# A change to a kernel

A Trainium2 kernel in raw Bass. Each change is traced through the code before it is run; then its result is given, and at the end why.

## The inputs

From the reference program:

~~~python
D_MODEL = 1024
BATCH = 1
SEQ = 2048
DEPTH = 1
CTX_LEN = 256
GRID_W = 64
D_MIX = D_MODEL
HEAD_DIM = 64
D_POOL = D_MIX // 4
D_RWKV = (D_MIX - D_POOL) // 2
D_HGRN = D_MIX - D_POOL - D_RWKV
POOL_WINDOWS = (2, 4, 8, 16)
N_POOL_GROUPS = len(POOL_WINDOWS)
POOL_GROUP = D_POOL // N_POOL_GROUPS
H_RWKV = D_RWKV // HEAD_DIM
H_HGRN = D_HGRN // HEAD_DIM
LORA_W = 64
LORA_A = 64
N_DIR = 2
HGRN_CHUNK = 32
D_RWKV_IN = 3 * D_RWKV + N_DIR * (LORA_W + LORA_A)
D_IN = D_POOL + D_RWKV_IN + 2 * D_HGRN + N_DIR * D_HGRN + D_MIX
ALPHA = float((2 * DEPTH) ** 0.25)
BETA = float((8 * DEPTH) ** -0.25)
LN_EPS = 1e-5
GN_EPS = 64e-5
RMS_EPS = 1e-6
DEPTH_2 = 2
INNER = D_MODEL
A_WIDTH = INNER // 2
B_WIDTH = INNER - A_WIDTH
B_HEADS = B_WIDTH // HEAD_DIM
B_KV_HEADS = B_HEADS // 4
KV_WIDTH = B_KV_HEADS * HEAD_DIM
CONV_WIDTH = 31
Q_BLOCK = 128
ROPE_THETA = 10000.0
C_WIDTH = INNER // 2
C_GROUPS = 4
C_GROUP_DIM = C_WIDTH // C_GROUPS
D_WIDTH = INNER - C_WIDTH
NA_ROWS = 8
def setup_inputs(seed=0):
    out = dict(first_inputs(seed))
    for name, value in second_inputs(seed + 1).items():
        if name != "x":
            out[name + "_2"] = value
    return out
def setup_inputs(seed=0):
    import zlib
    import numpy as np
    out = dict(_drawn_inputs(seed))
    spreads = {}
    factors = {'ctx': 3.826,
     'c_ctx': 3.764,
     'mod_b': 3.835,
     'pool_scale': 4.452,
     'rwkv_w_up': 3.406,
     'rwkv_a0': 8.0,
     'rwkv_gn_g': 7.727,
     'rwkv_gn_b': 8.0,
     'hgrn_norm_g': 7.279,
     'ln_b': 2.872,
     'ctx_2': 4.484,
     'ab_b_ada_2': 8.0,
     'ab_norm_g_2': 8.0,
     'ab_conv_b_2': 8.0,
     'ab_ln_g_2': 8.0,
     'ab_ln_b_2': 8.0,
     'ab_q_norm_g_2': 8.0,
     'ab_k_norm_g_2': 8.0,
     'cd_b_ada_2': 8.0,
     'cd_norm_g_2': 6.981,
     'cd_rpb_2': 8.0}
    for name, (base, spread) in spreads.items():
        noise = np.random.default_rng([zlib.crc32(name.encode()), seed]).standard_normal(out[name].shape)
        drawn = base * np.exp(spread * noise) if base else spread * noise
        out[name] = jnp.asarray(drawn.astype(out[name].dtype))
    for name, factor in factors.items():
        out[name] = (out[name] * factor).astype(out[name].dtype)
    return out
~~~

## The kernel

This version passes the check below. Parts that the changes do not touch are left out, as marked.

~~~python
from contextlib import ExitStack
import numpy as np
import concourse.bass as bass
from concourse import mybir
from concourse.alu_op_type import AluOpType as ALU
F32 = mybir.dt.float32
F32R = mybir.dt.float32r
ACT = mybir.ActivationFunctionType
AX = mybir.AxisListType.X
ds = bass.ds
P = 128
D = 1024
# ... lines 13 to 15 left out
T = SEQ + CTX
NT = 512
HD = 64
# ... lines 19 to 21 left out
        self.nc, self.ctx, self.name, self.all_sems = nc, ctx, name, []
# ... lines 23 to 26 left out
    def sb(self, name, shape, dt=F32):
        return self.ctx.enter_context(self.nc.sbuf_tensor(f"{self.name}_{name}", list(shape), dt))
    def banks(self, n):
        return [self.ctx.enter_context(self.nc.psum_tensor(f"{self.name}_bank{i}", [P, NT], F32)) for i in range(n)]
    def sem(self, name):
        self.all_sems.append(self.nc.alloc_semaphore(f"{self.name}_{name}"))
        return self.all_sems[-1]
# ... lines 34 to 37 left out
        self.eng, self.sem, self.done, self.base, self.n = eng, sem, 0, 0, 0
    def body(self, i, per):
        self.per, self.base, self.n = per, self.done + i * per, 0
# ... lines 41 to 117 left out
    W = 2 * P
# ... lines 119 to 125 left out
    CHUNKS = chunks_lat + [(SEQ, CTX)]
# ... lines 127 to 163 left out
        s.sem(x) for x in ("arrays_ready", "stored", "bon_ready", "bon_full", "bon_sum", "bon_out"))
# ... lines 165 to 461 left out
def norm_project(nc, name, x_lat, x_ctx, mod, gain, w, out, groups, ident, eps, later=(), conv=None, rwkv=None):
# ... lines 463 to 468 left out
    CHUNKS = [(c * NT, NT) for c in range(SEQ // NT)] + [(SEQ, CTX)]
    with ExitStack() as ctx:
# ... lines 471 to 498 left out
        with ExitStack() as ctx1:
# ... lines 500 to 504 left out
            idn = s1.sb("idn", [P, P])
# ... lines 506 to 519 left out
            ps = [ctx1.enter_context(nc.psum_tensor(f"{name}n_tr{u}", [P, KT, P], F32)) for u in range(2)]
            if later:
# ... lines 522 to 527 left out
                mp = [ctx1.enter_context(nc.psum_tensor(f"{name}n_mod{u}", [P, NT], F32)) for u in range(2)]
# ... lines 529 to 823 left out
        if conv:
            conv_w, conv_b, conv_out = conv
            K, R, HALF = conv_w.shape[0], conv_w.shape[0] // 2, SEQ // 2
            PARTS = [[(0, HALF, 0, HALF + R, R, 0)], [(HALF, HALF, HALF - R, SEQ, 0, 0), (SEQ, CTX, SEQ, CTX, R, HALF + 2 * R)]]
            SPAN = [HALF, HALF + 2 * R + CTX]
# ... lines 829 to 836 left out
            wt, cb = s.sb("wt", [P, 4, K]), s.sb("cb", [P, 4])
# ... lines 838 to 842 left out
        with nc.Block() as block:
# ... lines 844 to 892 left out
            def _(pe):
                for n in range(EARLY, M):
                    pe.wait_ge(w_split, n + 1)
                    for c, (t0, cnt) in chunks(n):
                        if uses(n, c):
                            pe.wait_ge(b_free[c], uses(n, c))
                        for k in range(KT):
                            mm = split_product(nc, ps[c][:, 0:cnt], [a[:, k, :] for a in w_part[n % 2]], [a[:, k, t0:t0 + cnt] for a in hT],
                                               k == 0, k == KT - 1)
                        mm.then_inc(b_full[c], 1)
            def copy_out(eng, copy, n, mine):
                if n >= EARLY + 2:
                    eng.wait_ge(o_out[n % 2], (n - EARLY) // 2 * 16)
                for c, (t0, cnt) in chunks(n):
                    if c in mine:
                        eng.wait_ge(b_full[c], uses(n, c) + 1)
                        copy(o[n % 2][:, t0:t0 + cnt], ps[c][:, 0:cnt]).then_inc(b_free[c], 1)
            @block.vector
            def _(dve):
                def convolve(i):
# ... lines 913 to 916 left out
                    for lo, hi in PADS[half]:
                        pads[0] += 1
                        nc.vector.memset(u[:, lo:hi], 0.0).then_inc(padded, 1)
# ... lines 920 to 929 left out
                    for k in range(K):
                        src, dst = u[:, k:k + SPAN[half]], (cz if k % 2 else y)[:, 0:SPAN[half]]
# ... lines 932 to 965 left out
            def _(act):
# ... lines 967 to 971 left out
                def cast_weights(n):
# ... lines 973 to 975 left out
                    nc.scalar.copy(w_part[n % 2][0][:], w_sb[n % 2][:]).then_inc(w_high, 1)
# ... lines 977 to 1001 left out
def out_project(nc, name, yT, zT, w, parts, kind, gain, bias):
    a = ALPHA if kind == "ln" else 1.0
    tiles = [(x_in, n, out, token0 + n * P, g) for g, (x_in, _, out, count, token0) in enumerate(parts) for n in range(count)]
    N = len(tiles)
    with ExitStack() as ctx:
# ... lines 1007 to 1018 left out
        st = [s.sb(f"st{u}", [P, 2, 6]) for u in range(2)]
# ... lines 1020 to 1035 left out
        with nc.Block() as block:
            @block.sync
            def _(sp):
# ... lines 1039 to 1053 left out
                for row, dst in rows:
                    sp.dma_start(dst[:], row.partition_broadcast(P)).then_inc(rows_in, 16)
# ... lines 1056 to 1064 left out
            def _(act):
# ... lines 1066 to 1069 left out
                for k in range(KT):
                    act.wait_ge(w_full[k], 16)
                    nc.scalar.copy(w_part[0][:, k, :], w_sb[:, k, :]).then_inc(w_high, 1)
# ... lines 1073 to 1086 left out
            def _(pe):
                def products(u, k):
                    for h in range(2):
                        mm = split_product(nc, ps[2 * u + h][:], [a[:, k, :] for a in m_part[u]],
                                           [a[:, k, h * NT:(h + 1) * NT] for a in w_part], k == 0, k == KT - 1)
                    return mm
                for u in range(2):
                    pe.wait_ge(m_split, u + 1)
                    for k in range(KT):
                        if u == 0:
                            pe.wait_ge(w_split, k + 1)
                        mm = products(u, k)
                    mm.then_inc(y_full, 1)
                with pe.Fori(0, N // 2 - 1) as i:
                    for u in range(2):
                        pe.wait_ge(m_split, i * 2 + u + 3)
                        pe.wait_ge(res_ready, i * 2 + u + 1)
                        for k in range(KT):
                            mm = products(u, k)
                        mm.then_inc(y_full, 1)
# ... lines 1107 to 1118 left out
            def _(dve):
# ... lines 1120 to 1125 left out
                def finish(t):
# ... lines 1127 to 1135 left out
                    dst = o if kind == "plain" else r
# ... lines 1137 to 1172 left out
class Pooling:
    ROWS, W = SEQ // HD, HD
# ... lines 1175 to 1240 left out
    def beside(self, act, n):
        pass
D_R = 384
MT_R = D_R // P
CH = T // P
DECAY = 0.6065306597126334
def step_of(d, c):
    nl, ncx = SEQ // P, CTX // P
    if d == 0:
        return c - nl if c >= nl else c + ncx
    return ncx - 1 - (c - nl) if c >= nl else ncx + nl - 1 - c
def rwkv_scan(nc, R, E, masks, levels, eye, ident, YR):
    C = HD
    NG = MT_R
    NU = 2 * NG
    NCX, NLT = CTX // P, SEQ // P
# ... lines 1257 to 1316 stand in the diff
                            m, d = divmod(u, 2)
# ... lines 1318 to 1324 stand in the diff
                            for d in range(2):
                                tok = k * (2 * P) + (b - 2) * P if d == 0 else k * (-2 * P) + (NS - 1 - b) * P
                                sp.dma_start(YR[d, g * P:(g + 1) * P, tok:tok + P], Y[g][:, d, :, :].rearrange("p c t -> p (c t)")).then_inc(y_out[g], 16)
                scan(step)
                for g in range(NG):
                    sp.wait_ge(y_out[g], 32 * (NLT + 1))
            @block.gpsimd
            def _(pool):
                for g in range(NG):
                    nc.gpsimd.memset(S[0][g][:], 0.0).then_inc(zeroed, 1)
                pool.wait_ge(const_in, 16 * 5)
# ... lines 1336 to 1342 stand in the diff
                    nc.gpsimd.tensor_tensor(x[:, X_I, :].rearrange("p (c t) -> p c t", c=2), ey[:].rearrange("p (c t) -> p c t", c=2),
                                            ends.unsqueeze(2).broadcast_to([P, 2, C]), ALU.mult)
# ... lines 1345 to 1364 stand in the diff
                    nxt = after(k, b)
                    if nxt:
                        fronts(*nxt)
                fronts(0, 0)
                scan(step)
            @block.tensor
            def _(pe):
                pe.wait_ge(const_in, 16 * 5)
# ... lines 1373 to 1443 stand in the diff
                        else:
                            nxt = after(k, b)
                            made = nxt[0] * (2 * NU) + (nxt[1] + 1) * NU if nxt else NS * NU
                            pe.wait_ge(m4_done, made)
                        for u in range(2):
                            for cp, h in LANES:
                                t = CHUNKS[cp]
                                mm(gram[HEADS[h], cp, u * P:u * P + HD], tk[t, K_KA, u, HEADS[h]], tk[t, K_V, u, HEADS[h]], stop=False)
                            for cp, h in LANES:
                                t = CHUNKS[cp]
                                last = mm(gram[HEADS[h], cp, u * P:u * P + HD], tk[t, K_BE, u, HEADS[h]], x12[t, u, h, 1, :], start=False)
                            for cp, h in LANES:
                                t = CHUNKS[cp]
                                mm(gram[HEADS[h], cp, u * P + HD:(u + 1) * P], tk[t, K_V, u, HEADS[h]], tk[t, K_KR, u, HEADS[h]], stop=False)
                            for cp, h in LANES:
                                t = CHUNKS[cp]
                                last = mm(gram[HEADS[h], cp, u * P + HD:(u + 1) * P], x12[t, u, h, 1, :], tk[t, K_AR, u, HEADS[h]], start=False)
                    else:
                        n = 0 if w == "f" else 1
                        pe.wait_ge(evac[g], done + 12 + n)
                        for u in range(2):
# ... lines 1465 to 1525 stand in the diff
                    elif w in "fs":
                        n = 0 if w == "f" else 1
                        dve.wait_ge(prod[g], made + 14 + n)
                        if n == 0:
# ... lines 1530 to 1545 stand in the diff
    NLT, NCX = SEQ // P, CTX // P
    HU = HALF // P
    PHASES = [(m, d) for m in range(MT_R) for d in range(2)]
    NP = len(PHASES)
    WALK = [sorted(range(CH), key=lambda c: step_of(d, c)) for d in range(2)]
    NU = NP * CH
    ORDER = ((0, 1), (1, 0))
    LEAD, NK = 3, 5
    PAIRS = LV // 2
    MC = 2 * PAIRS * HD
    REGIONS = (slice(0, HALF), slice(HALF, SEQ), slice(SEQ, T))
    BLOCKS = [T >> (j + 1) for j in range(LV - 1)]
    STARTS = [sum(BLOCKS[:j]) for j in range(LV)]
    with ExitStack() as ctx:
        s = Scope(nc, ctx, "hg")
        q, v = [s.sb(f"q{u}", [P, SEQ]) for u in range(2)], [s.sb(f"v{u}", [P, T]) for u in range(2)]
# ... lines 1562 to 1565 left out
        LVL = [s.sb(f"lv{u}", [P, LV, HALF]) for u in range(2)]
        mk, idn = s.sb("mk", [P, 2, MC]), s.sb("idn", [P, P])
        ones = s.sb("ones", [P, P])
        KI = [s.sb(f"KI{u}", [P, 3, P]) for u in range(NK)]
        PR = [s.sb(f"P{u}", [P, 2, MC]) for u in range(2)]
        S = [s.sb(f"S{u}", [P, HD]) for u in range(6)]
        Y = [s.sb(f"Y{u}", [P, HALF]) for u in range(2)]
        sc = [ctx.enter_context(nc.psum_tensor(f"hg_sc{u}", [P, 2, NT], F32)) for u in range(2)]
        yb = ctx.enter_context(nc.psum_tensor("hg_yb", [P, 2, NT], F32))
        tb = [ctx.enter_context(nc.psum_tensor(f"hg_tb{u}", [P, NT], F32)) for u in range(2)]
# ... lines 1576 to 1611 left out
        with nc.Block() as block:
            @block.sync
            def _(sp):
# ... lines 1615 to 1629 left out
                sp.dma_start(mk[:], masks).then_inc(const_in, 16)
                sp.dma_start(idn[:], ident).then_inc(const_in, 16)
                sp.dma_start(ones[:], head_ones).then_inc(const_in, 16)
                load_z(1)
                for p, (m, d) in enumerate(PHASES):
# ... lines 1635 to 1638 left out
                    for w, t0 in enumerate(runs(d) if d else ()):
                        sp.wait_ge(y_added, m * NLT + (w + 1) * HU)
                        sp.dma_start(YH[m * P:(m + 1) * P, t0:t0 + HALF], Y[t0 // HALF][:]).then_inc(y_out[t0 // HALF], 16)
# ... lines 1642 to 1679 left out
            def _(act):
# ... lines 1681 to 1695 left out
                def level(p, w, j):
# ... lines 1697 to 1707 left out
                    nc.scalar.copy(early, keys).then_inc(k_level[w], 1)
                    act.wait_ge(q_step[w], (LV + 1) * p + j + 1)
                    nc.scalar.copy(late, asks).then_inc(q_level[w], 1)
                def turned(g):
                    if g >= NK:
                        act.wait_ge(sc_prod, g - NK + 1)
                        act.wait_ge(y_prod, latents(g - NK + 1))
                    act.wait_ge(t_prod, g + 1)
                    nc.scalar.copy(KI[g % NK][:].rearrange("p a t -> p (a t)"), tb[g % 2][:, 0:3 * P]).then_inc(t_evac, 1)
                def keep(g):
# ... lines 1718 to 1723 left out
                    nc.scalar.copy(Y[w][:, t:t + P].rearrange("p (a t) -> p a t", a=2), yb[:, :, 0:HD]).then_inc(y_kept, 1)
# ... lines 1725 to 1751 left out
            def _(dve):
# ... lines 1753 to 1779 left out
                def state(g, i):
                    p, n, m, d, c = unit(g)
                    at = 2 * c + ORDER[d][i]
                    dve.wait_ge(sc_prod, g + 1)
                    kv = sc[g % 2][:, ORDER[d][i], MC:MC + HD]
                    new = S[(2 * g + i + 1) % 6]
# ... lines 1786 to 1811 left out
                def add_same(p, w):
# ... lines 1813 to 1815 left out
                    nc.vector.tensor_tensor(Y[w][:], Y[w][:], k[p % 2][:, w * HALF:(w + 1) * HALF], ALU.add).then_inc(same_added, 1)
# ... lines 1817 to 1853 left out
            def _(pe):
                def turn(g):
# ... lines 1856 to 1866 left out
                    for a in range(2):
                        chunk = slice(c * P + a * HD, c * P + (a + 1) * HD)
                        for x in range(2):
                            last = nc.tensor.matmul(tb[g % 2][x * HD:(x + 1) * HD, (1 + a) * P:(2 + a) * P], v[m % 2][:, chunk], idn[:], start=True, stop=True)
                    last.then_inc(t_prod, 1)
                def front(g):
                    p, n, m, d, c = unit(g)
                    pe.wait_ge(t_evac, g + 1)
                    if g >= 2:
                        pe.wait_ge(states, 2 * (g - 1))
                        pe.wait_ge(pr_ready, latents(g - 1))
                    for a in range(2):
                        for h in range(2):
                            ra, rh = slice(a * HD, (a + 1) * HD), slice(h * HD, (h + 1) * HD)
                            last = nc.tensor.matmul(sc[g % 2][rh, a, MC:MC + HD], KI[g % NK][ra, 0, rh], KI[g % NK][ra, 1 + a, rh], start=True, stop=True)
                    if c < NLT:
                        w = (n - NCX) // HU
                        if (n - NCX) % HU == 0:
                            pe.wait_ge(q_level[w], LV * (p + 1))
                            pe.wait_ge(k_level[w], LV * (p + 1))
                        for j in range(LV):
                            for h in range(2):
                                for a in range(2):
                                    rh = slice(h * HD, (h + 1) * HD)
                                    t = (c * P + a * HD) % HALF
                                    tl = slice(t, t + HD)
                                    last = nc.tensor.matmul(sc[g % 2][side(a, j), h, spot(a, j)], LVL[w][rh, j, tl], LVL[w][rh, j, tl], start=True, stop=True)
                    last.then_inc(sc_prod, 1)
# ... lines 1895 to 1910 left out
                def back(g):
                    p, n, m, d, c = unit(g)
                    pe.wait_ge(pr_ready, latents(g + 1))
                    for i in range(PAIRS):
                        for a in range(2):
                            for h in range(2):
                                rh = slice(h * HD, (h + 1) * HD)
                                last = nc.tensor.matmul(yb[rh, a, 0:HD], KI[g % NK][:, 1 + a, rh], PR[g % 2][:, h, spot(a, 2 * i)],
                                                        start=False, stop=(i + 1 == PAIRS))
                    last.then_inc(y_prod, 1)
                def same(p, i):
# ... lines 1922 to 1927 left out
                    for h in range(2):
                        rh = slice(h * HD, (h + 1) * HD)
                        last = nc.tensor.matmul(yb[rh, i % 2, :], ones[:, rh], k[p % 2][:, i * NT:(i + 1) * NT], start=True, stop=True)
# ... lines 1931 to 1947 left out
def head_norm(nc, name, items, mean_ones, gather, spread, rope=None, before=None, later=None):
    with ExitStack() as ctx:
        s = Scope(nc, ctx, name)
        WMAX = max(it["w"] for it in items)
        NI, SLOTS, W, NG = len(items), 3, SEQ // 8, 8
# ... lines 1953 to 1969 left out
        bank = [banks[0:4], banks[4:8]]
        first = before[0](nc, ctx, *before[1], banks[4:8])
        MC = 384
# ... lines 1973 to 1982 left out
        sums, means, centered, squared, gathered, root, inverse = (
            s.sem(n) for n in ("sums", "means", "centered", "squared", "gathered", "root", "inverse"))
        spreaded, scaled, normed, turned, rotated, partial = (s.sem(n) for n in ("spread", "scaled", "normed", "turned", "rotated", "partial"))
# ... lines 1986 to 1995 left out
                def load(n):
                    it, u = items[n], n % SLOTS
                    if n >= SLOTS:
                        sp.wait_ge(stored[u], 16 * (n // SLOTS))
                    for dst, key in ((a, "a"), (b, "b"), (p, "plus")):
                        if it[key] is not None:
                            sp.dma_start(dst[u][:, 0:it["w"]], it[key]).then_inc(a_in[u], 16)
# ... lines 2003 to 2183 left out
    CHUNKS = [(c * NT, NT) for c in range(4)] + [(SEQ, CTX)]
# ... lines 2185 to 2296 left out
    def load(self, sp, h, q_src, k_src):
        sp.wait_ge(self.raw_used, h)
        for r in range(2):
            sp.dma_start(self.raw_q[r * HD:(r + 1) * HD, :], q_src).then_inc(self.raw_full, 16)
            sp.dma_start(self.raw_k[r * HD:(r + 1) * HD, :], k_src).then_inc(self.raw_full, 16)
# ... lines 2302 to 2316 left out
def attention(nc, QK, VT, ident, tops, yT, row0):
    NK = T // P
# ... lines 2319 to 2357 left out
        idn, one = s.sb("idn", [P, P]), s.sb("one", [P, HD])
# ... lines 2359 to 2723 left out
def fourier(nc, PT, w, dft_c, dft_l, yT):
# ... lines 2725 to 2729 left out
    ORDER = [BANKS, BANKS, BANKS, sorted(BANKS, key=lambda b: b[0])]
# ... lines 2731 to 2866 left out
def neighbours(nc, QKV, rpb, one_hot, ident, yT, row0):
    NH, QT, ROW = 8, SEQ // P, 64
    R, NDC, NDD = 8, 31, 16
# ... lines 2870 to 2872 left out
    def window(j):
        lo = min(max(2 * j - 4, 0), SEQ // ROW - R)
        inner = 2 <= j < QT - 2
        return lo, R + inner, lo - 2 * j + R - 1, inner
    with ExitStack() as ctx:
# ... lines 2878 to 2880 left out
        idn = s.sb("idn", [P, P])
# ... lines 2882 to 2901 left out
        ta, tb = (ctx.enter_context(nc.psum_tensor(f"na_t{n}", [P, NT], F32)) for n in "ab")
# ... lines 2903 to 2911 left out
        def slots(j):
            lo, rows, _, _ = window(j)
# ... lines 2914 to 2918 left out
        with nc.Block() as block:
            @block.sync
            def _(sp):
# ... lines 2922 to 2930 left out
                sp.dma_start(idn[:], ident).then_inc(idn_in, 16)
# ... lines 2932 to 2939 left out
            def _(pe):
                def scores(n):
                    p, j = STEPS[n]
                    lo, rows, _, _ = window(j)
# ... lines 2944 to 2994 left out
                nc.tensor.transpose(ta[0:64, 0:P], raw[:], idn[:]).then_inc(raw_turned, 1)
# ... lines 2996 to 3024 left out
            def _(dve):
                def add(n):
                    p, j = STEPS[n]
                    lo, rows, d0, inner = window(j)
# ... lines 3029 to 3034 left out
                def maxima(n):
# ... lines 3036 to 3038 left out
                    if window(j)[3]:
                        rows[0] += 1
                        row = sw[n % 2][:, :, NT:NKEY]
                        nc.vector.tensor_tensor(row, row, bi[:, 2 * p:2 * p + 2, R, :], ALU.add).then_inc(row_added, 1)
# ... lines 3043 to 3048 left out
                def inverse(n):
# ... lines 3050 to 3054 left out
                    nc.vector.tensor_copy(rep[:], rs[:].rearrange("p (h o) -> p h o", o=1).broadcast_to([P, 2, HD])).then_inc(rep_ready, 1)
# ... lines 3056 to 3069 left out
                nc.vector.memset(tb[:], 0.0).then_inc(zeroed, 1)
# ... lines 3071 to 3084 left out
                nc.vector.tensor_copy(bi[:], bt[:, :, 3:3 + R + 1, :]).then_inc(inner_ready, 1)
                dve.wait_ge(inner_ready, 1)
                nc.vector.memset(bi[0:64, :, R, :], MASK / SC).then_inc(masked, 1)
# ... lines 3088 to 3106 left out
            def _(act):
                def keep_ctx(n):
# ... lines 3109 to 3112 left out
                    nc.scalar.copy(sw[n % 2][:, :, NT:w + CTX], win[:, 1, :, 0:w + CTX - NT]).then_inc(ctx_out, 1)
# ... lines 3114 to 3122 left out
                def take(n, h):
# ... lines 3124 to 3127 left out
                    nc.scalar.copy(pt[n % 2][:, h, 4:4 + w, :].rearrange("p a b -> p (a b)"), tb[:, 0:w * P]).then_inc(tb_out, 1)
                def keep_values(p, t):
# ... lines 3130 to 3133 left out
                    nc.scalar.copy(v[p % 2][:, g[0]:g[-1] + 1, :].rearrange("p a b -> p (a b)"), ta[:, 0:len(g) * P]).then_inc(v_ready, 1)
# ... lines 3135 to 3161 left out
def program(nc, a, out):
# ... lines 3163 to 3167 left out
    R, E = scratch("rwkv_chunks", (CH, MT_R, 2, P, 5, P)), scratch("rwkv_ends", (P, 6, 2 * CH))
# ... lines 3169 to 3209 left out
def constants():
# ... lines 3211 to 3218 left out
            c["head_spread"][16 * j + h, j, h * HD:(h + 1) * HD] = 1
    t = np.arange(HD)
    c["inv_count"] = np.zeros((P, 2, HD), f)
    for g, win in enumerate((2, 4, 8, 16)):
        left = win // 2
        n = np.minimum(t + win - 1 - left, HD - 1) + 1 - np.maximum(t - left, 0)
        c["inv_count"][g % 2 * HD:(g % 2 + 1) * HD, g // 2] = 1.0 / n
    m = np.ones((2, T), f)
    m[0, 0::HD], m[1, HD - 1::HD] = 0, 0
    c["seg_64"] = np.broadcast_to(m, (P, 2, T)).copy()
    s, t = np.arange(P)[:, None], np.arange(P)[None]
    lv = np.zeros((P, 2, 7, P), f)
    for d in range(2):
        for j in range(7):
            b = 2 ** j
            late_t, late_s = t % (2 * b) >= b, s % (2 * b) >= b
            lv[:, d, j] = (s // (2 * b) == t // (2 * b)) & ((late_t & ~late_s) if d == 0 else (~late_t & late_s))
# ... lines 3236 to 3248 stand in the diff
    ang = np.concatenate([(tok // 64).astype(f)[:, None] * inv, (tok % 64).astype(f)[:, None] * inv], -1).astype(f)
    c["rope_cos"], c["rope_sin"] = (np.tile(np.repeat(fn(ang).T, 2, axis=0), (2, 1)).astype(f) for fn in (np.cos, np.sin))
    c["rope_swap"] = np.zeros((P, P), f)
    for i in range(0, P, 2):
        c["rope_swap"][i + 1, i], c["rope_swap"][i, i + 1] = -1.0, 1.0
    n = np.arange(P)
    a = 2 * np.pi * (np.outer(n, n) % P) / P
    c["dft_c"] = np.stack([np.cos(a), np.sin(a)], 1).astype(f)
    m = np.arange(256)[:, None]
    c["dft_l"] = np.zeros((P, 2, 8, 2, 256), f)
    for r in range(8):
        a = 2 * np.pi * ((m * (8 * np.arange(256)[None] + r)) % SEQ) / SEQ
        for j, v in enumerate((np.cos(a), -np.sin(a))):
            c["dft_l"][:, :, r, j] = v.reshape(2, P, 256).transpose(1, 0, 2)
    c["one_hot"] = np.zeros((64, 64, P), f)
    for wq in range(64):
# ... lines 3265 to 3289 left out
~~~

## The check

Each version is built for the chip and then run in the instruction-level simulator with its race detector on. The run must end, and the outputs must be finite and agree with the reference within bounds. A version can fail by a data race, a semaphore race, a deadlock, NaN or inf, wrong values, a read of memory that it has not written, or a refusal by the build. The simulator fills memory that was never written with NaN and refuses most reads of bytes that still belong to an earlier tile.

## Change 1, to the kernel above

~~~diff
--- before.py
+++ after.py
@@ -1257,60 +1257,79 @@
     NS = NCX + NLT
     LV = 6
     X_I, X_AL, X_RH, X_BE, X_KA, X_V = range(6)
-    K_AL, K_BE, K_KA, K_V, K_A, K_AR, K_KL, K_KR, K_AT, K_LB, K_Z, K_W0 = 0, 1, 2, 3, 4, 5, 6, 7, 8, 9, 15, 16
+    K_AL, K_BE, K_KA, K_V, K_A, K_AR, K_KL, K_KR, K_S0, K_AT, K_Z, K_W0 = 0, 1, 2, 3, 4, 5, 6, 7, 8, 9, 10, 11
     HEADS = [slice(h * HD, (h + 1) * HD) for h in range(2)]
     CHUNKS = [slice(c * C, (c + 1) * C) for c in range(2)]
     LANES = [(cp, h) for h in range(2) for cp in range(2)]
     PHASES = [(w, b) for b in range(1, LV) for w in "zn"] + [("x", 0), ("p", 0), ("f", 0), ("s", 0)]
-    AHEAD = {1: 0, 3: 1, 5: 2, 7: 3, 9: 4, 10: 5}
+    AHEAD = {0: 0, 2: 1, 4: 2, 6: 3, 8: 4, 9: 5}
     PRODS, EVACS = 15, 14
     with ExitStack() as ctx:
         s = Scope(nc, ctx, "rsc")
         X = [[s.sb(f"X{b}{u}", [P, 6, P]) for u in range(NU)] for b in range(2)]
         XE = [s.sb(f"XE{b}", [P, 2, P]) for b in range(2)]
-        TK = [[s.sb(f"TK{b}{g}", [P, 17, 2, P]) for g in range(NG)] for b in range(2)]
+        TK = [[s.sb(f"TK{b}{g}", [P, 12, 2, P]) for g in range(NG)] for b in range(2)]
         W = [[s.sb(f"W{b}{g}", [P, 2, 2, P]) for g in range(NG)] for b in range(2)]
         X12 = [s.sb(f"X12{g}", [P, 2, 2, 2, HD]) for g in range(NG)]
         PQ = [s.sb(f"PQ{g}", [P, 2, 2, 2, HD]) for g in range(NG)]
         GY = [s.sb(f"GY{g}", [P, 2, 2, 2, HD]) for g in range(NG)]
         Y = [s.sb(f"Y{g}", [P, 2, 2, HD]) for g in range(NG)]
         S = [[s.sb(f"S{a}{g}", [P, 2, HD]) for g in range(NG)] for a in range(2)]
-        mk = s.sb("mk", [P, 2, 5, C])
-        lv = s.sb("lv", [P, 2, LV, P])
+        mk = s.sb("mk", [P, 2, 6, C])
+        lv = s.sb("lv", [P, LV, 2, 2, P])
         ey = s.sb("ey", [P, P])
         idn = s.sb("idn", [P, P])
         e = s.sb("e", [P, NU, 2 * CH])
         gram = ctx.enter_context(nc.psum_tensor("rsc_gram", [P, 2, NT], F32))
-        pq = ctx.enter_context(nc.psum_tensor("rsc_pq", [P, 2, NT], F32))
-        db = [ctx.enter_context(nc.psum_tensor(f"rsc_db{g}", [P, NT], F32)) for g in range(NG)]
-        tb = ctx.enter_context(nc.psum_tensor("rsc_tb", [P, 4, P], F32))
+        db = [ctx.enter_context(nc.psum_tensor(f"rsc_db{g}", [P, 2, NT], F32)) for g in range(NG)]
         const_in, zeroed = s.sem("const_in"), s.sem("zeroed")
         x_in = [s.sems(f"x_in{b}", NU) for b in range(2)]
-        xe_ready, tl_full, tl_done, gram_full, m4_done, lb_part, lb_ready = (
-            s.sem(n) for n in ("xe_ready", "tl_full", "tl_done", "gram_full", "m4_done", "lb_part", "lb_ready"))
+        xe_ready, tl_full, tl_done, gram_full, m4_done, start_ready = (
+            s.sem(n) for n in ("xe_ready", "tl_full", "tl_done", "gram_full", "m4_done", "start_ready"))
         prod, evac, gy_done, y_out = (s.sems(n, NG) for n in ("prod", "evac", "gy_done", "y_out"))
         def scan(step):
             for n in range(NS):
                 step(n // 2, n % 2, n >= NCX)
         def after(k, b):
             return None if k == NLT // 2 and b == 1 else ((k, 1) if b == 0 else (k + 1, 0))
-        def walk(k, b, emit, phase, front):
+        def walk(k, b, emit, phase, turned, grams):
             nxt = after(k, b)
             for i, (w, lev) in enumerate(PHASES):
                 for g in range(NG):
                     phase(k, b, emit, w, lev, g)
+                    if nxt and i in AHEAD and g == 0:
+                        turned(*nxt, AHEAD[i])
                 if nxt and i in AHEAD:
-                    front(*nxt, AHEAD[i])
+                    grams(*nxt, AHEAD[i])
+        def other(t):
+            return slice(C, P) if t.start == 0 else slice(0, C)
+        def rows_of(u, t):
+            return t if u == 0 else other(t)
+        def alpha_rho(x, h, u, cp):
+            flat = x[HEADS[h], :, :].rearrange("p a t -> p (a t)")
+            if u % 2 == 0:
+                return x[HEADS[h], X_AL:X_RH + 1, CHUNKS[cp]]
+            if cp == 0:
+                return flat[:, X_AL * P + C:X_AL * P + 3 * C].rearrange("p (a t) -> p a t", a=2)
+            return flat[:, X_AL * P:X_AL * P + 6 * C].rearrange("p (a t) -> p a t", a=2)[:, :, 0:C]
         with nc.Block() as block:
             @block.sync
             def _(sp):
+                def load(b, u, src):
+                    x = X[b][u]
+                    if u % 2 == 0:
+                        sp.dma_start(x[:, X_AL:, :], src).then_inc(x_in[b][u], 16)
+                        return
+                    sp.dma_start(x[:, X_RH:, :], src[:, 1:, :]).then_inc(x_in[b][u], 16)
+                    for t in CHUNKS:
+                        sp.dma_start(x[:, X_AL, other(t)], src[:, 0, t]).then_inc(x_in[b][u], 16)
                 for dst, src in ((mk, masks), (lv, levels), (ey, eye), (idn, ident), (e, E)):
                     sp.dma_start(dst[:], src).then_inc(const_in, 16)
                 for b in range(2):
                     for u in range(NU):
                         m, d = divmod(u, 2)
                         c = NLT + b if d == 0 else NS - 1 - b
-                        sp.dma_start(X[b][u][:, X_AL:, :], R[c, m, d]).then_inc(x_in[b][u], 16)
+                        load(b, u, R[c, m, d])
                 def step(k, b, emit):
                     if k < NLT // 2:
                         for u in range(NU):
@@ -1318,7 +1337,7 @@
                             c = k * 2 + b if d == 0 else k * -2 + (NLT - 1 - b)
                             if d == 0:
                                 sp.wait_ge(evac[m], k * (2 * EVACS) + (b * EVACS + 12))
-                            sp.dma_start(X[b][u][:, X_AL:, :], R[c, m, d]).then_inc(x_in[b][u], 16)
+                            load(b, u, R[c, m, d])
                     if emit:
                         for g in range(NG):
                             sp.wait_ge(evac[g], k * (2 * EVACS) + (b + 1) * EVACS)
@@ -1336,7 +1355,7 @@
                 def scaled(k, b, u):
                     f = k * (2 * NU) + (b * NU + u)
                     x = X[b][u]
-                    pool.wait_ge(x_in[b][u], k * 16 + 16)
+                    pool.wait_ge(x_in[b][u], (k + 1) * (16 if u % 2 == 0 else 48))
                     if f >= 2:
                         pool.wait_ge(tl_full, f - 1)
                     ends = e[:, u, k * 4 + 2 * b:k * 4 + 2 * b + 2]
@@ -1345,20 +1364,17 @@
                     nc.gpsimd.tensor_tensor(XE[u % 2][:].rearrange("p a (c t) -> p a c t", c=2),
                                             x[:, X_BE:X_KA + 1, :].rearrange("p a (c t) -> p a c t", c=2),
                                             ends.unsqueeze(1).unsqueeze(3).broadcast_to([P, 2, 2, C]), ALU.mult).then_inc(xe_ready, 1)
-                def levels_of(k, b, u):
+                def start_of(k, b, u):
                     g, d, f = u // 2, u % 2, k * (2 * NU) + (b * NU + u)
                     pool.wait_ge(m4_done, f + 1)
                     tk = TK[b][g]
-                    nc.gpsimd.tensor_tensor(tk[:, K_LB:K_LB + LV, d, :], tk[:, K_A:K_A + 1, d, :].broadcast_to([P, LV, P]), lv[:, d, :, :],
-                                            ALU.mult).then_inc(lb_part, 1)
-                    pool.wait_ge(lb_part, f + 1)
-                    nc.gpsimd.tensor_tensor(W[b][g][:, d, :, :], tk[:, K_AT:K_LB + 1, d, :], ey[:].unsqueeze(1).broadcast_to([P, 2, P]),
-                                            ALU.add).then_inc(lb_ready, 1)
+                    nc.gpsimd.tensor_tensor(W[b][g][:, d, :, :], tk[:, K_S0:K_AT + 1, d, :], ey[:].unsqueeze(1).broadcast_to([P, 2, P]),
+                                            ALU.add).then_inc(start_ready, 1)
                 def fronts(k, b):
                     scaled(k, b, 0)
                     scaled(k, b, 1)
                     for u in range(NU):
-                        levels_of(k, b, u)
+                        start_of(k, b, u)
                         if u + 2 < NU:
                             scaled(k, b, u + 2)
                 def step(k, b, emit):
@@ -1373,71 +1389,73 @@
                 pe.wait_ge(zeroed, NG)
                 def mm(out, l, r, start=True, stop=True):
                     return nc.tensor.matmul(out, l, r, start=start, stop=stop)
-                def front(k, b, u):
+                def turned(k, b, u):
                     f = k * (2 * NU) + (b * NU + u)
                     x = X[b][u]
-                    begun = f > 0
                     pe.wait_ge(xe_ready, f + 1)
-                    if begun:
-                        pe.wait_ge(tl_done, f)
+                    if f:
+                        pe.wait_ge(m4_done, f)
                     for j, src in enumerate((x[:, X_AL, :], XE[u % 2][:, 0, :], XE[u % 2][:, 1, :], x[:, X_V, :])):
-                        t = nc.tensor.transpose(tb[:, j, :], src, idn[:])
+                        t = nc.tensor.transpose(gram[:, 0, j * P:(j + 1) * P], src, idn[:])
                     t.then_inc(tl_full, 1)
-                    if begun:
-                        pe.wait_ge(m4_done, f)
+                def grams(k, b, u):
+                    f = k * (2 * NU) + (b * NU + u)
+                    x = X[b][u]
+                    pe.wait_ge(tl_done, f + 1)
                     for a, at in ((X_BE, 0), (X_KA, 2 * C)):
                         for cp, h in LANES:
-                            mm(gram[CHUNKS[cp], h, at:at + 2 * C], x[HEADS[h], a, CHUNKS[cp]], x[HEADS[h], X_AL:X_RH + 1, CHUNKS[cp]])
+                            mm(gram[CHUNKS[cp], h, at:at + 2 * C], x[HEADS[h], a, CHUNKS[cp]], alpha_rho(x, h, u, cp))
                     for cp, h in LANES:
-                        last = mm(gram[CHUNKS[cp], h, 4 * C:5 * C], x[HEADS[h], X_AL, CHUNKS[cp]], x[HEADS[h], X_BE, CHUNKS[cp]])
+                        mm(gram[CHUNKS[cp], h, 5 * C:6 * C], x[HEADS[h], X_AL, rows_of(u % 2, CHUNKS[cp])], x[HEADS[h], X_BE, CHUNKS[cp]])
+                    for cp, h in LANES:
+                        last = mm(gram[rows_of(u % 2, CHUNKS[cp]), h, 4 * C:5 * C], x[HEADS[h], X_BE, CHUNKS[cp]], x[HEADS[h], X_AL, rows_of(u % 2, CHUNKS[cp])])
                     last.then_inc(gram_full, 1)
                 def phase(k, b, emit, w, lev, g):
                     tk, wt, d = TK[b][g], W[b][g], db[g]
+                    flat = d[:].rearrange("p b t -> p (b t)")
                     done = k * (2 * EVACS) + b * EVACS
                     if w == "z":
                         if lev == 1:
                             if g == 0:
                                 pe.wait_ge(tl_done, k * (2 * NU) + (b + 1) * NU)
-                            pe.wait_ge(lb_ready, k * (2 * NU) + (b * NU + 2 * g + 2))
+                            pe.wait_ge(start_ready, k * (2 * NU) + (b * NU + 2 * g + 2))
                         if done + lev > 1:
                             pe.wait_ge(evac[g], done + 2 * (lev - 1))
-                        for u in range(2):
+                        for h in range(2):
+                            for u in range(2):
+                                for t in CHUNKS:
+                                    last = mm(d[rows_of(u, t), u, HEADS[h]], tk[t, K_A, u, HEADS[h]], wt[t, u, 1, HEADS[h]])
+                        if lev == 1:
                             for h in range(2):
-                                for t in CHUNKS:
-                                    at = u * P + h * HD
-                                    last = mm(d[t, at:at + HD], tk[t, K_LB + lev, u, HEADS[h]], wt[t, u, 0, HEADS[h]])
-                        if lev == 1:
-                            for u in range(2):
-                                for h in range(2):
+                                for u in range(2):
                                     for t in CHUNKS:
-                                        at = 2 * P + u * P + h * HD
-                                        last = mm(d[t, at:at + HD], tk[t, K_KL, u, HEADS[h]], tk[t, K_V, u, HEADS[h]])
+                                        last = mm(d[rows_of(u, t), u, P + h * HD:P + (h + 1) * HD], tk[t, K_KL, u, HEADS[h]], tk[t, K_V, u, HEADS[h]])
                     elif w == "n":
                         pe.wait_ge(evac[g], done + 2 * lev - 1)
-                        for u in range(2):
-                            for h in range(2):
-                                at = 2 * u * P + h * HD
-                                if lev < LV - 1:
+                        for h in range(2):
+                            if lev < LV - 1:
+                                for u in range(2):
                                     for t in CHUNKS:
-                                        mm(d[t, at:at + HD], wt[t, u, 1, HEADS[h]], tk[t, K_Z, u, HEADS[h]])
-                                for t in CHUNKS:
-                                    last = mm(d[t, P + at:P + at + HD], tk[t, K_Z, u, HEADS[h]], wt[t, u, 1, HEADS[h]])
+                                        z, at = rows_of(u, t), 2 * P + 3 * P * u + h * HD
+                                        mm(flat[t, at:at + HD], wt[z, u, 0, HEADS[h]], tk[z, K_Z, u, HEADS[h]])
+                            for u in range(2):
+                                for z in CHUNKS:
+                                    at = 3 * P * u + h * HD
+                                    last = mm(flat[z, at:at + HD], tk[z, K_Z, u, HEADS[h]], wt[z, u, 0, HEADS[h]])
                     elif w == "x":
                         pe.wait_ge(evac[g], done + 10)
-                        for u in range(2):
-                            for h in range(2):
+                        for h in range(2):
+                            for u in range(2):
                                 for t in CHUNKS:
-                                    at = (2 * u + h) * P
-                                    last = mm(d[t, at:at + P], wt[t, u, 1, HEADS[h]], tk[t, K_AL:K_W0 + 1:K_W0 - K_AL, u, HEADS[h]])
+                                    z = rows_of(u, t)
+                                    last = mm(d[t, u, h * P:(h + 1) * P], wt[z, u, 0, HEADS[h]], tk[z, K_AL:K_W0 + 1:K_W0 - K_AL, u, HEADS[h]])
                     elif w == "p":
                         x12 = X12[g]
                         pe.wait_ge(evac[g], done + 11)
-                        if g:
-                            pe.wait_ge(evac[g - 1], done + 12)
                         for u in range(2):
                             for cp, h in LANES:
                                 t = CHUNKS[cp]
-                                last = mm(pq[HEADS[h], cp, u * P:(u + 1) * P], x12[t, u, h, 0, :], tk[t, K_BE:K_AR + 1:K_AR - K_BE, u, HEADS[h]])
+                                last = mm(d[HEADS[h], cp, u * P:(u + 1) * P], x12[t, u, h, 0, :], tk[t, K_BE:K_AR + 1:K_AR - K_BE, u, HEADS[h]])
                         last.then_inc(prod[g], 1)
                         if g:
                             pe.wait_ge(gy_done[g - 1], k * 2 + (b + 1))
@@ -1465,61 +1483,63 @@
                             cp = n if u == 0 else 1 - n
                             for q in HEADS:
                                 at = 2 * P + n * P + u * HD
-                                last = mm(d[q, at:at + HD], PQ[g][q, u, cp, 0, :], S[n][g][q, u, :])
+                                last = mm(d[q, 0, at:at + HD], PQ[g][q, u, cp, 0, :], S[n][g][q, u, :])
                         if emit:
                             for u in range(2):
                                 cp = n if u == 0 else 1 - n
                                 for q in HEADS:
                                     at = u * P + cp * HD
-                                    last = mm(d[q, at:at + HD], S[n][g][q, u, :], PQ[g][q, u, cp, 1, :])
+                                    last = mm(d[q, 0, at:at + HD], S[n][g][q, u, :], PQ[g][q, u, cp, 1, :])
                     last.then_inc(prod[g], 1)
                 for u in range(NU):
-                    front(0, 0, u)
-                scan(lambda k, b, emit: walk(k, b, emit, phase, front))
+                    turned(0, 0, u)
+                    grams(0, 0, u)
+                scan(lambda k, b, emit: walk(k, b, emit, phase, turned, grams))
             @block.scalar
             def _(act):
                 act.wait_ge(const_in, 16 * 5)
-                def front(k, b, u):
+                def turned(k, b, u):
                     act.wait_ge(tl_full, k * (2 * NU) + (b * NU + u + 1))
-                    nc.scalar.copy(TK[b][u // 2][:, K_AL:K_V + 1, u % 2, :], tb[:]).then_inc(tl_done, 1)
+                    nc.scalar.copy(TK[b][u // 2][:, K_AL:K_V + 1, u % 2, :], gram[:, 0, :].rearrange("p (a t) -> p a t", a=4)).then_inc(tl_done, 1)
                 def phase(k, b, emit, w, lev, g):
                     made = k * (2 * PRODS) + b * PRODS
                     if w == "z":
                         act.wait_ge(prod[g], made + 2 * lev - 1)
                         n = 2 if lev == 1 else 1
-                        nc.scalar.copy(TK[b][g][:, K_Z:K_Z + n, :, :].rearrange("p a u t -> p (a u t)"), db[g][:, 0:n * 2 * P]).then_inc(evac[g], 1)
+                        nc.scalar.copy(TK[b][g][:, K_Z:K_Z + n, :, :].rearrange("p a u t -> p u a t"), db[g][:, :, 0:n * P].rearrange("p u (a t) -> p u a t", a=n)).then_inc(evac[g], 1)
                     elif w == "x":
                         act.wait_ge(prod[g], made + 11)
-                        nc.scalar.mul(X12[g][:].rearrange("p u h a k -> p (u h a k)"), db[g][:], -1.0).then_inc(evac[g], 1)
+                        nc.scalar.mul(X12[g][:].rearrange("p u h a k -> p u (h a k)"), db[g][:, :, 0:2 * P], -1.0).then_inc(evac[g], 1)
                     elif w == "p":
                         act.wait_ge(prod[g], made + 13)
                         nc.scalar.copy(GY[g][:].rearrange("p c u a k -> p c (u a k)"), gram[:, :, 0:2 * P]).then_inc(gy_done[g], 1)
                 for u in range(NU):
-                    front(0, 0, u)
-                scan(lambda k, b, emit: walk(k, b, emit, phase, front))
+                    turned(0, 0, u)
+                scan(lambda k, b, emit: walk(k, b, emit, phase, turned, lambda k, b, u: None))
             @block.vector
             def _(dve):
                 dve.wait_ge(const_in, 16 * 5)
                 for g in range(NG):
                     dve.sem_inc(y_out[g], 32)
-                def front(k, b, u):
+                def grams(k, b, u):
                     f = k * (2 * NU) + (b * NU + u)
                     dve.wait_ge(gram_full, f + 1)
                     dst = TK[b][u // 2][:, K_A:K_AT + 1, u % 2, :].rearrange("p a (h t) -> p h a t", h=2)
-                    src = gram[:, :, 0:5 * C].rearrange("p h (a t) -> p h a t", a=5)
-                    nc.vector.tensor_tensor(dst, src, mk[:, u % 2, :, :].unsqueeze(1).broadcast_to([P, 2, 5, C]), ALU.mult).then_inc(m4_done, 1)
+                    src = gram[:, :, 0:6 * C].rearrange("p h (a t) -> p h a t", a=6)
+                    nc.vector.tensor_tensor(dst, src, mk[:, u % 2, :, :].unsqueeze(1).broadcast_to([P, 2, 6, C]), ALU.mult).then_inc(m4_done, 1)
                 def phase(k, b, emit, w, lev, g):
                     made = k * (2 * PRODS) + b * PRODS
                     d = db[g]
                     if w == "n":
                         dve.wait_ge(prod[g], made + 2 * lev)
-                        lo = 0 if lev < LV - 1 else 1
-                        wt = W[b][g][:, :, lo:, :]
-                        nc.vector.tensor_tensor(wt, wt, d[:].rearrange("p (u a t) -> p u a t", u=2, a=2)[:, :, lo:, :], ALU.subtract).then_inc(evac[g], 1)
+                        ways = slice(0, 2 if lev < LV - 1 else 1)
+                        made_of = lv[:, lev, :, ways, :].bitcast(mybir.dt.uint32)
+                        new = d[:].rearrange("p b t -> p (b t)")[:, 0:6 * P].rearrange("p (u a t) -> p u a t", u=2, a=3)[:, :, 0::2, :]
+                        nc.vector.copy_predicated(W[b][g][:, :, ways, :], made_of, new[:, :, ways, :]).then_inc(evac[g], 1)
                     elif w == "p":
                         dve.wait_ge(prod[g], made + 12)
                         for u in range(2):
-                            src = pq[:, :, u * P:(u + 1) * P].rearrange("p c (a t) -> p c a t", a=2)
+                            src = d[:, :, u * P:(u + 1) * P].rearrange("p c (a t) -> p c a t", a=2)
                             plus = X[b][2 * g + u][:, X_I:X_RH + 1:X_RH - X_I, :].rearrange("p a (c t) -> p c a t", c=2)
                             last = nc.vector.tensor_tensor(PQ[g][:, u, :, :, :], src, plus, ALU.add)
                         last.then_inc(evac[g], 1)
@@ -1530,16 +1550,16 @@
                             dve.wait_ge(gy_done[g], k * 2 + (b + 1))
                         gs = GY[g][:].rearrange("p c u a k -> p (c u a) k")
                         gs = gs[:, 0::6, :] if n == 0 else gs[:, 4:1:-2, :]
-                        sums = d[:, 2 * P + n * P:2 * P + (n + 1) * P].rearrange("p (u k) -> p u k", u=2)
+                        sums = d[:, 0, 2 * P + n * P:2 * P + (n + 1) * P].rearrange("p (u k) -> p u k", u=2)
                         st = nc.vector.tensor_tensor(S[1 - n][g][:], sums, gs, ALU.add)
                         if n and emit:
                             dve.wait_ge(y_out[g], k * 64 + (b - 1) * 32)
-                            st = nc.vector.tensor_tensor(Y[g][:], d[:, 0:2 * P].rearrange("p (u c t) -> p u c t", u=2, c=2),
+                            st = nc.vector.tensor_tensor(Y[g][:], d[:, 0, 0:2 * P].rearrange("p (u c t) -> p u c t", u=2, c=2),
                                                          GY[g][:, :, :, 1, :].rearrange("p c u t -> p u c t"), ALU.add)
                         st.then_inc(evac[g], 1)
                 for u in range(NU):
-                    front(0, 0, u)
-                scan(lambda k, b, emit: walk(k, b, emit, phase, front))
+                    grams(0, 0, u)
+                scan(lambda k, b, emit: walk(k, b, emit, phase, lambda k, b, u: None, grams))
 def hgrn(nc, PT, q0, i0, z0, masks, ident, head_ones, YH):
     LV = 6
     HALF = SEQ // 2
@@ -3236,13 +3256,13 @@
     spots = [[lv[0:HD, :, 2 * i + (x != half), 0:HD] for x in range(2) for i in range(3)] for half in range(2)]
     c["hgrn_masks"] = np.concatenate([np.concatenate(x, 2) for x in spots], 0)
     s, t = np.arange(HD)[:, None], np.arange(HD)[None]
-    c["rwkv_masks"], c["rwkv_levels"] = np.zeros((P, 2, 5, HD), f), np.zeros((P, 2, 6, P), f)
+    c["rwkv_masks"], c["rwkv_levels"] = np.zeros((P, 2, 6, HD), f), np.zeros((P, 6, 2, 2, P), f)
     for d in range(2):
         strict, incl = (s < t, s <= t) if d == 0 else (s > t, s >= t)
         small = lv[0:HD, d, 0:6, 0:HD].copy()
-        small[:, 0] *= -1
-        c["rwkv_masks"][:, d] = np.tile(np.stack([strict, incl, strict, incl, small[:, 0].T], 1), (2, 1, 1))
-        c["rwkv_levels"][:, d] = np.tile(small, (2, 1, 2))
+        c["rwkv_masks"][:, d] = np.tile(np.stack([-1.0 * strict, incl, strict, incl, -small[:, 0], -small[:, 0].T], 1), (2, 1, 1))
+        for way, x in enumerate((small, small.transpose(2, 1, 0))):
+            c["rwkv_levels"][:, :, d, way] = np.tile(x, (2, 1, 2))
     c["eye_64"] = np.tile(np.eye(HD, dtype=f), (2, 2))
     tok = np.arange(SEQ)
     inv = f(10000.0) ** (-np.arange(16, dtype=f) / f(16))
~~~

### Trace

1. The diff, hunk by hunk.
   - Indices: `K_S0` = 8, `K_AT` = 9, `K_Z` = 10, `K_W0` = 11. `TK` has 12 slots instead of 17, and `AHEAD` is keyed 0,2,4,6,8,9.
   - PSUM: `pq` and `tb` go; `db[g]` grows to `[P, 2, NT]`.
   - Constants: `mk` gets 6 planes and `lv` becomes `[P, LV, 2, 2, P]`.
   - Sync: odd u loads X in three DMAs, with the alpha chunks swapped.
   - Pool: `levels_of` becomes `start_of`.
   - PE: `front` splits into `turned` and `grams`, and transposes go into `gram[:, 0, :]`. Phases z, n, x and p are rewritten.
   - ACT: new sources and views. DVE: the subtract becomes `copy_predicated`.
   - Host masks change sign and layout.

2. Space. PSUM was 2+2+3+1 banks with `NG = MT_R` = 384/128 = 3. It is now `gram` 2 plus 3×2 = 8 banks, exactly the 8 of the partition. SBUF: `TK` drops 6×5×1 KiB, `lv` grows 6 KiB and `mk` grows 0.5 KiB. Both fit.

3. Loads. `x[:, X_RH:, :]` has 4 planes and `src[:, 1:, :]` has 4 of 5. The two alpha halves fill `X_AL` with chunks exchanged. That is 3×16 = 48 per load, and Pool waits `(k + 1) * (16 if u % 2 == 0 else 48)`. Can a later load fill the count early? The next load of the same X sits behind `evac[m]` +12 of that step, well after Pool's wait was met. The odd u follows the even u on the same sync queue, so it has that wait too. The full count means that all three landed.

4. `alpha_rho`, odd u. For cp=0, alpha is at X_AL·128+64 and rho at X_RH·128 = X_AL·128+128, so 2×64 contiguous is right. For cp=1, alpha is at X_AL·128 and rho at X_AL·128+192; a split of 384 into two runs of 192, taking the first 64 of each, gives 0 and 192. Right.

5. Gram planes. Columns 0–255 give A, AR, KL and KR. Columns 5C:6C hold AT at natural rows, and 4C:5C hold S0 at `rows_of`. Both chunks are written, so all 6C columns on 128 rows exist before DVE reads `0:6 * C`. Host plane 4 is `-small[:, 0]` in [s,t], and plane 5 is its transpose. The row swap does not matter to masks tiled equally over both halves.

6. Algebra. Let M be the current inverse: W way 0 = Mᵀ at swapped rows for u=1, and way 1 = M at natural rows. L = Aᵀ with the mask `-1.0 * strict`. Phase z gives Z = L·M at `rows_of(u, t)`. Phase n way 0 is Zᵀ·Mᵀ = (MLM)ᵀ at z rows, and way 1 is MLM at t rows. At level lev M is block diagonal with blocks 2^lev, so the positions of `lv[lev]` receive −M·N·M, which the old subtract gave as well. Way 0 uses `small` and way 1 its transpose. The mask zeros are +0.0, since `small` is no longer negated, so the uint32 view is zero there. The last level updates way 0 only, and x reads only way 0.

7. Does x meet the right rows? `K_AL` transposed from the swapped X puts chunk t at `other(t)` for u=1, and `K_W0` comes from `rows_of`. The lhsT and rhs both use z, and the output uses t. The stepped slice 0:12:11 picks 0 and 11. Later phases read natural `X12`.

8. The `db` views. Phase n writes flat 0, 256, 384 and 640, each 128 wide. DVE's `(u a t)` with a=3, `0::2`, reads 0, 256, 384, 640. No run crosses column 512. The z copy reads bank u columns 0:n·128, with both halves written at level 1. x reads 0:256 per bank.

9. PE row tiles. The Trainium skill's PSUM page says that writes from different row tiles into one bank × quadrant at once collide. z: bank 0 straight, bank 1 crossed. n: columns 0, 384 and 256 are bank 0, row z to z; column 640 is bank 1, row `other(t)` to t. x: bank u likewise. So every bank × quadrant has one row tile across a phase. p maps row cp to bank cp, which differs, but it follows `evac` 11; f and s map q to q in bank 0 after `evac` 12 and 13. In `gram`, row h goes to bank h in every plane, S0 included.

10. Is the shared `gram` safe? `turned` waits for `m4_done` f, so DVE has read the earlier grams. `grams` waits for `tl_done` f+1, so ACT has read the transposes. At a new step, the GY of g=2 from the previous step could still be in `gram`. DVE's f phase waits for `gy_done[g]`, then increments `evac[g]` to +13, and PE's s phase waits for `done + 12 + n` = +13. PE passes that before the next `turned`, so the order holds. Phase p g=0 waits for `m4_done` of all six units, the last issued at i=9.

11. `db` handovers. z waits for 2(lev−1), n for 2lev−1, x for 10, p for 11 and f for 12. Each equals the last reader's increment. The dropped wait on `evac[g - 1]` guarded only the shared `pq`, which p no longer writes.

12. Deadlock? At i=0: PE does z g0, `turned`, z g1, z g2, `grams`; ACT does z g0, turned copy, z g1, z g2; DVE does `grams` before n. At i=8 PE's `turned` 4 needs `m4_done` from i=6, already issued. At i=9 u=5 needs `xe_ready`: Pool reaches `scaled` 5 after `start_of` 3, whose grams were at i=6. PE's n g1 needs ACT's z copies from i=8, which precede ACT's wait for `tl_full`. At startup f=0 skips the wait. The first `turned` of a step needs X from the previous step's sync load, which waits for that step's `evac` 12 only. The last step has no `nxt`, and loads stop at k=8. No cycle appears.

13. Reuse of `TK[nb]` and `W[nb]`. ACT writes `TK` after `tl_full`, which PE raises after the previous step's matmuls; the skill says that MATMULs complete in program order. Pool writes `W` after `m4_done`, further along that chain. `XE[u % 2]` still waits for `tl_full` f−1.

14. `copy_predicated` operands: mask in SBUF, data in PSUM, output in SBUF, all from partition 0. That is one PSUM input, as the skill's PSUM page allows. Three free dimensions match the `tensor_tensor` of `grams`. The float mask is viewed at equal width. W was initialised by Pool, ordered through `start_ready` and `prod`.

15. Weighing. No fault was found. The riskiest new access is the transposes written over `gram` bank 0, closed across units by `pe.wait_ge(m4_done, f)` and across steps by the `gy_done` wait carried through `evac`. The remaining risk is an operand form of the predicated copy, or an unseen line. The forecast is a pass.

Verdict before the run: it passes the check (chance of passing: 83 in 100).

### Result

The version passed the check.

## Why change 1 passed

A near version failed with a data race:

~~~text
PsumBankConflict: PSUM bank conflict (core 0): PE WRITE(rsc_db0) and the earlier PE WRITE(rsc_db0) both use PSUM bank 3, partitions 0-31, and nothing orders them: the earlier instruction is PE instruction #4286 and engine PE is only synchronized with PE instructions through #4235. PSUM collision: two Tensor Engine matmuls from different row tiles (stationary operands at SBUF partitions 64 and 0, tiling mode 64x64) write the same PSUM bank quadrant (partitions 0-63 and 0-63) without ordering. The PE array runs different row tiles of one tiling mode concurrently; on trn2 this is NRT error 1004 (PSUM_COLLISION) at 4 or more fp32 columns per matmul and silently wrong sums at 1-2 columns.
[cut]
~~~

From that version to this one (the hunks that bear on the fault; 6 others are left out):

~~~diff
--- before.py
+++ after.py
@@ -1407,10 +1407,11 @@
                             mm(gram[CHUNKS[cp], h, at:at + 2 * C], x[HEADS[h], a, CHUNKS[cp]], alpha_rho(x, h, u, cp))
                     for cp, h in LANES:
-                        mm(gram[CHUNKS[cp], h, 4 * C:5 * C], x[HEADS[h], X_AL, rows_of(u % 2, CHUNKS[cp])], x[HEADS[h], X_BE, CHUNKS[cp]])
+                        mm(gram[CHUNKS[cp], h, 5 * C:6 * C], x[HEADS[h], X_AL, rows_of(u % 2, CHUNKS[cp])], x[HEADS[h], X_BE, CHUNKS[cp]])
                     for cp, h in LANES:
-                        last = mm(gram[rows_of(u % 2, CHUNKS[cp]), h, 5 * C:6 * C], x[HEADS[h], X_BE, CHUNKS[cp]], x[HEADS[h], X_AL, rows_of(u % 2, CHUNKS[cp])])
+                        last = mm(gram[rows_of(u % 2, CHUNKS[cp]), h, 4 * C:5 * C], x[HEADS[h], X_BE, CHUNKS[cp]], x[HEADS[h], X_AL, rows_of(u % 2, CHUNKS[cp])])
                     last.then_inc(gram_full, 1)
                 def phase(k, b, emit, w, lev, g):
                     tk, wt, d = TK[b][g], W[b][g], db[g]
+                    flat = d[:].rearrange("p b t -> p (b t)")
                     done = k * (2 * EVACS) + b * EVACS
                     if w == "z":
@@ -1436,9 +1437,10 @@
                                 for u in range(2):
                                     for t in CHUNKS:
-                                        z = rows_of(u, t)
-                                        mm(d[t, u, HEADS[h]], wt[z, u, 1, HEADS[h]], tk[z, K_Z, u, HEADS[h]])
+                                        z, at = rows_of(u, t), 2 * P + 3 * P * u + h * HD
+                                        mm(flat[t, at:at + HD], wt[z, u, 0, HEADS[h]], tk[z, K_Z, u, HEADS[h]])
                             for u in range(2):
                                 for z in CHUNKS:
-                                    last = mm(d[z, u, P + h * HD:P + (h + 1) * HD], tk[z, K_Z, u, HEADS[h]], wt[z, u, 1, HEADS[h]])
+                                    at = 3 * P * u + h * HD
+                                    last = mm(flat[z, at:at + HD], tk[z, K_Z, u, HEADS[h]], wt[z, u, 0, HEADS[h]])
                     elif w == "x":
                         pe.wait_ge(evac[g], done + 10)
@@ -1531,7 +1533,8 @@
                     if w == "n":
                         dve.wait_ge(prod[g], made + 2 * lev)
-                        lo = 0 if lev < LV - 1 else 1
-                        made_of = lv[:, lev, :, lo:, :].bitcast(mybir.dt.uint32)
-                        nc.vector.copy_predicated(W[b][g][:, :, lo:, :], made_of, d[:, :, 0:2 * P].rearrange("p u (a t) -> p u a t", a=2)[:, :, lo:, :]).then_inc(evac[g], 1)
+                        ways = slice(0, 2 if lev < LV - 1 else 1)
+                        made_of = lv[:, lev, :, ways, :].bitcast(mybir.dt.uint32)
+                        new = d[:].rearrange("p b t -> p (b t)")[:, 0:6 * P].rearrange("p (u a t) -> p u a t", u=2, a=3)[:, :, 0::2, :]
+                        nc.vector.copy_predicated(W[b][g][:, :, ways, :], made_of, new[:, :, ways, :]).then_inc(evac[g], 1)
                     elif w == "p":
                         dve.wait_ge(prod[g], made + 12)
~~~

The easiest place to break was the PSUM output of phase n. For u=1, `z = rows_of(u, t)` makes one way crossed (stationary rows z, output rows t, the other half) and the other way straight (z to z). The near version put both in `d[..., u, ...]`: `d[t, u, HEADS[h]]` beside `d[z, u, P + h * HD:P + (h + 1) * HD]`. With `gram` on banks 0–1, `db[0]` takes banks 2–3, so u=1 is bank 3. The message names bank 3 and row tiles 64 and 0, both writing partitions 0–63; in those lines only a crossed and a straight product of u=1 make such a pair, and no wait stands between them.

This version writes straight products at `3 * P * u + h * HD`, columns 0 and 384, and the other way at `2 * P + 3 * P * u + h * HD`, columns 256 (straight too, since u=0 swaps no rows) and 640 (crossed). For u=1 the straight 384–511 lies in the first bank and the crossed 640–767 in the second, so each bank quadrant sees one row tile. `a=3` with `[:, :, 0::2, :]` reads those four columns back.

The deciding rule, in the message and in the Trainium skill's PSUM page, is that different row tiles of one tiling mode may not write one bank quadrant unordered. Chip behaviour is not run.

The trace in hindsight. The forecast was right. Step 9 decided it: it took each bank quadrant and found one row tile per phase, with columns 0, 384 and 256 in the first bank and 640 in the second. Step 8 confirmed that the reader uses the same columns. The recounts hold: 2+2+3+1 and 2+3×2 banks, 48 per odd load, the waits 2(lev−1), 2lev−1, 10, 11 and 12. Step 15 left open whether the operand form of the predicated copy is accepted; the pass settles that for the build and the simulator. It also bears out step 12's answer on a deadlock and step 10's on the shared `gram`.

To carry over. When a change to 64-row matmuls lets some outputs cross to the other partition half, list for each bank and quadrant the stationary start rows that write it between two waits; straight and crossed products of one tiling mode that write the same quadrant need different banks, or a wait or an explicit drain between them.
